# A change to a kernel

A Trainium2 kernel in Tile. Each change is traced through the code before it is run; then its result is given, and at the end why.

## The inputs

From the reference program:

~~~python
D_MODEL = 1024
BATCH = 1
SEQ = 512
DEPTH = 1
POOL_WINDOWS = (2, 4, 8, 16)
N_POOL_GROUPS = len(POOL_WINDOWS)
POOL_WIDTH = D_MODEL // 2
POOL_GROUP = POOL_WIDTH // N_POOL_GROUPS
N_HEADS = 4
HEAD_DIM = D_MODEL // 16
V_HEAD_DIM = 2 * HEAD_DIM
QK_WIDTH = N_HEADS * 2 * HEAD_DIM
ATTN_WIDTH = N_HEADS * V_HEAD_DIM
Q_BLOCK = 128
OFF_POOL = 0
OFF_Q = OFF_POOL + POOL_WIDTH
OFF_K = OFF_Q + QK_WIDTH
OFF_V = OFF_K + QK_WIDTH
OFF_GP = OFF_V + ATTN_WIDTH
OFF_GA = OFF_GP + D_MODEL
IN_WIDTH = OFF_GA + D_MODEL
N_GROUPS = 4
EXPERTS_PER_GROUP = 8
N_EXPERTS = N_GROUPS * EXPERTS_PER_GROUP
TOP_K = 2
D_EXPERT = D_MODEL // 2
ROW_BLOCK = 512
EPS = 1e-6
kernel_name = "hybrid_pool_diffattn_hmoe_block"
_drawn_inputs = setup_inputs
def setup_inputs(seed: int = 0) -> dict:
    key = jax.random.key(seed)
    ks = jax.random.split(key, 24)
    f32 = jnp.float32
    nrm = lambda k, shape, fan: jax.random.normal(k, shape, f32) * (fan ** -0.5)
    gain = lambda k, shape: 1.0 + 0.02 * jax.random.normal(k, shape, f32)
    L = DEPTH
    return {
        "x": jax.random.normal(ks[0], (BATCH, SEQ, D_MODEL), f32),
        "norm1_g": gain(ks[1], (L, D_MODEL)),
        "w_in": nrm(ks[2], (L, D_MODEL, IN_WIDTH), D_MODEL),
        "pool_w": nrm(ks[3], (L, N_POOL_GROUPS, POOL_GROUP, POOL_GROUP), POOL_GROUP),
        "pool_scale": gain(ks[4], (L, POOL_WIDTH)),
        "w_pool_up": nrm(ks[5], (L, POOL_WIDTH, D_MODEL), POOL_WIDTH),
        "q_norm_g": gain(ks[6], (L, HEAD_DIM)),
        "k_norm_g": gain(ks[7], (L, HEAD_DIM)),
        "lambda_q1": 0.1 * jax.random.normal(ks[8], (L, HEAD_DIM), f32),
        "lambda_k1": 0.1 * jax.random.normal(ks[9], (L, HEAD_DIM), f32),
        "lambda_q2": 0.1 * jax.random.normal(ks[10], (L, HEAD_DIM), f32),
        "lambda_k2": 0.1 * jax.random.normal(ks[11], (L, HEAD_DIM), f32),
        "subln_g": gain(ks[12], (L, V_HEAD_DIM)),
        "w_attn_up": nrm(ks[13], (L, ATTN_WIDTH, D_MODEL), ATTN_WIDTH),
        "w_out": nrm(ks[14], (L, D_MODEL, D_MODEL), D_MODEL),
        "norm2_g": gain(ks[15], (L, D_MODEL)),
        "w_router_group": nrm(ks[16], (L, D_MODEL, N_GROUPS), D_MODEL),
        "b_router_group": 0.01 * jax.random.normal(ks[17], (L, N_GROUPS), f32),
        "w_router_expert": nrm(ks[18], (L, D_MODEL, N_EXPERTS), D_MODEL),
        "b_router_expert": 0.01 * jax.random.normal(ks[19], (L, N_EXPERTS), f32),
        "w_expert_gate": nrm(ks[20], (L, N_EXPERTS, D_MODEL, D_EXPERT), D_MODEL),
        "w_expert_up": nrm(ks[21], (L, N_EXPERTS, D_MODEL, D_EXPERT), D_MODEL),
        "w_expert_down": nrm(ks[22], (L, N_EXPERTS, D_EXPERT, D_MODEL), D_EXPERT),
    }
def setup_inputs(seed=0):
    import zlib
    import numpy as np
    out = dict(_drawn_inputs(seed))
    spreads = {}
    factors = {'pool_scale': 11.037,
     'q_norm_g': 3.502,
     'k_norm_g': 5.683,
     'lambda_k1': 8.0,
     'lambda_q2': 8.0,
     'subln_g': 11.306,
     'b_router_group': 20.548,
     'b_router_expert': 16.386,
     'norm2_g': 4.089}
    for name, (base, spread) in spreads.items():
        noise = np.random.default_rng([zlib.crc32(name.encode()), seed]).standard_normal(out[name].shape)
        drawn = base * np.exp(spread * noise) if base else spread * noise
        out[name] = __import__('jax').numpy.asarray(drawn.astype(out[name].dtype))
    for name, factor in factors.items():
        out[name] = (out[name] * factor).astype(out[name].dtype)
    return out
~~~

## The kernel

This version passes the check below. Parts that the changes do not touch are left out, as marked.

~~~python
import math
from contextlib import ExitStack
import concourse.bass as bass
import concourse.tile as tile
from concourse import mybir
from concourse.bass import ds
from concourse._compat import with_exitstack
F32 = mybir.dt.float32
F32R = mybir.dt.float32r
BF16 = mybir.dt.bfloat16
I32 = mybir.dt.int32
AF = mybir.ActivationFunctionType
OP = mybir.AluOpType
AX = mybir.AxisListType
ET = mybir.EngineType
SEQ, D = 512, 1024
NT, ND = SEQ // 128, D // 128
H, HD = 4, 64
POOL_W = (2, 4, 8, 16)
OFF_POOL, OFF_Q, OFF_K, OFF_V, OFF_GP, OFF_GA = 0, 512, 1024, 1536, 2048, 3072
NG, EPG, NE = 4, 8, 32
DE = 512
CAP = 64
NOV = 16
EPS = 1e-6
LAM_INIT = 0.8 - 0.6 * math.exp(-0.3 * 0)
NEG = -1.0e30
NBIG = 21
NSM = 9
@with_exitstack
def hybrid_block_kernel(
    ctx: ExitStack,
    tc: tile.TileContext,
    x: bass.AP,
    norm1_g: bass.AP,
    w_in: bass.AP,
    pool_w: bass.AP,
    pool_scale: bass.AP,
    w_pool_up: bass.AP,
# ... lines 40 to 57 left out
):
# ... lines 59 to 61 left out
    w_in, w_pool_up, w_attn_up, w_out = w_in[0], w_pool_up[0], w_attn_up[0], w_out[0]
    w_gate, w_up, w_down = w_gate[0], w_up[0], w_down[0]
    const = ctx.enter_context(tc.tile_pool(name="const", bufs=1))
    tiny = ctx.enter_context(tc.tile_pool(name="tiny", bufs=3))
    big = ctx.enter_context(tc.tile_pool(name="big", bufs=NBIG))
    sm = ctx.enter_context(tc.tile_pool(name="sm", bufs=NSM))
    psum = ctx.enter_context(tc.tile_pool(name="psum", bufs=8, space=bass.MemoryType.PSUM))
    ctx.enter_context(tc.manual_schedule())
    names = iter(range(10 ** 6))
    def S(shape, dt=F32, name="s"):
        return big.tile(shape, dt, tag="S", name=f"{name}{next(names)}")
    def T(name="t"):
        return sm.tile([128, 528], F32, tag="T", name=f"{name}{next(names)}")
    def bank(name="b", shape=(128, 512)):
        return psum.tile(list(shape), F32, tag="B", name=f"{name}{next(names)}")
    def small(shape, tag, dt=F32, bufs=3):
        return tiny.tile(shape, dt, tag=tag, name=f"{tag}{next(names)}", bufs=bufs)
    mm = nc.tensor.matmul
    tt = nc.vector.tensor_tensor
    ts = nc.vector.tensor_scalar
    stt = nc.vector.scalar_tensor_tensor
    def f(ap):
        return ap.bitcast(F32)
    xt = [S([128, 2, D], name="x") for _ in range(2)]
    def x_tile(t):
        return xt[t // 2][:, t % 2, :]
    def load_x(t):
        nc.sync.dma_start(x_tile(t), x_rows[t * 128:(t + 1) * 128, :])
    def bcast(ap, n):
        return bass.AP(tensor=ap.tensor, offset=ap.offset, ap=[[0, 128], [1, n]])
    def load_piece(w, k0, c0):
        st = S([128, 4, 512], name="w")
        nc.sync.dma_start(st, w[k0 * 128:(k0 + 4) * 128, c0:c0 + 512].rearrange("(k p) c -> p k c", p=128))
        return st
    def split_piece(st):
        hi = S([128, 4, 512], F32R, name="wh")
        nc.scalar.copy(hi, st)
        lo = S([128, 4, 512], F32R, name="wl")
        tt(lo, st, f(hi), op=OP.subtract)
        return hi, lo
    pieces = []
    for c0 in (OFF_Q, OFF_K, OFF_V, OFF_POOL, OFF_GP, OFF_GP + 512, OFF_GA):
        pieces += [(w_in, 0, c0), (w_in, 4, c0)]
    pieces += [(w_pool_up, 0, 0), (w_pool_up, 0, 512), (w_attn_up, 0, 0)]
    pieces += [(w_in, 0, OFF_GA + 512), (w_in, 4, OFF_GA + 512), (w_attn_up, 0, 512)]
    pieces += [(w_out, 0, 0), (w_out, 4, 0), (w_out, 0, 512), (w_out, 4, 512)]
    staged, ready = {}, {}
    n_loaded = [0]
    def stage_next():
        i = n_loaded[0]
        if i < len(pieces):
            staged[i] = load_piece(*pieces[i])
            n_loaded[0] += 1
    def make_ready(i):
        if i < len(pieces) and i not in ready:
            ready[i] = split_piece(staged.pop(i))
    for t in range(NT):
        load_x(t)
        if t == 0:
            g1 = S([128, 2, D], name="g1")[:, 0, :]
            nc.sync.dma_start(g1, bcast(norm1_g, D))
    stage_next()
    stage_next()
    jp = const.tile([128, 128], F32, name="jp")
    nc.gpsimd.iota(jp, pattern=[[1, 128]], base=0, channel_multiplier=-1, allow_small_or_imprecise_dtypes=True)
    ident = const.tile([128, 128], F32, name="ident")
    ts(ident, jp, 0.0, None, op0=OP.is_equal)
    mhalf = const.tile([128, 8], F32, name="mhalf")
    nc.gpsimd.memset(mhalf, -0.5)
    def rsqrt(r, ms):
        nc.gpsimd.tensor_tensor(r, ms, mhalf[:, :ms.shape[-1]], op=OP.pow)
    qk_g = const.tile([128, 2], F32, name="qk_g")
    lam_v = const.tile([128, 4, HD], F32, name="lam_v")
    cols = const.tile([128, 8], F32, name="cols")
    wgrp = S([128, 4, 4, 128], name="wgrp")
    wr = const.tile([128, ND, NG + NE], F32, name="wr")
    br = const.tile([128, NG + NE], F32, name="br")
    def load_consts():
        for i, g in enumerate((q_norm_g, k_norm_g)):
            for m in range(2):
                nc.gpsimd.dma_start(qk_g[m * 64:(m + 1) * 64, i:i + 1],
                                    bass.AP(tensor=g.tensor, offset=g.offset, ap=[[1, 64], [1, 1]]))
        for i, v in enumerate((lambda_q1, lambda_k1, lambda_q2, lambda_k2)):
            nc.gpsimd.dma_start(lam_v[:, i, :], bcast(v, HD))
        nc.gpsimd.dma_start(cols[:, 0:4], bass.AP(tensor=pool_scale.tensor, offset=pool_scale.offset,
                                                  ap=[[1, 128], [128, 4]]))
        nc.gpsimd.dma_start(cols[:, 4:5], bass.AP(tensor=subln_g.tensor, offset=subln_g.offset,
                                                  ap=[[1, 128], [1, 1]]))
        nc.gpsimd.dma_start(wgrp[:, 0], pool_w[0].rearrange("g c d -> c g d"))
        nc.gpsimd.dma_start(wr[:, :, :NG], w_rg[0].rearrange("(p j) n -> p j n", j=ND))
        nc.gpsimd.dma_start(wr[:, :, NG:], w_re[0].rearrange("(p j) n -> p j n", j=ND))
        nc.gpsimd.dma_start(br[:, :NG], bcast(b_rg, NG))
        nc.gpsimd.dma_start(br[:, NG:], bcast(b_re, NE))
    load_consts()
    bias4 = S([128, H, SEQ], name="bias")
    rc = const.tile([128, 16], F32, name="rc")
    neglam = const.tile([128, 1], F32, name="neglam")
    def late_consts():
        dist = T("dist")
        nc.gpsimd.iota(dist[:, :SEQ], pattern=[[-1, SEQ]], base=SEQ - 128, channel_multiplier=1,
                       allow_small_or_imprecise_dtypes=True)
        for h in range(H):
            nc.gpsimd.tensor_scalar(bias4[:, h, :], dist[:, :SEQ], -(2.0 ** (-8.0 * (h + 1) / H)), None, op0=OP.mult)
            nc.gpsimd.affine_select(bias4[:, h, :], bias4[:, h, :], pattern=[[-1, SEQ]], base=SEQ - 128,
                                    channel_multiplier=1, compare_op=OP.is_ge, fill=NEG)
        nc.gpsimd.iota(rc, pattern=[[1, 16]], base=1, channel_multiplier=0, allow_small_or_imprecise_dtypes=True)
        nc.vector.reciprocal(rc, rc)
        ts(qk_g[:, 0:1], qk_g[:, 0:1], HD ** -0.5, None, op0=OP.mult)
        ts(cols[:, 4:5], cols[:, 4:5], 1.0 - LAM_INIT, None, op0=OP.mult)
        lsum = const.tile([128, 2], F32, name="lsum")
        lscr = const.tile([128, HD], F32, name="lscr")
        for i in range(2):
            stt(lscr, lam_v[:, 2 * i, :], 1.0, lam_v[:, 2 * i + 1, :], op0=OP.mult, op1=OP.mult,
                accum_out=lsum[:, i:i + 1])
        nc.scalar.activation(lsum, lsum, AF.Exp)
        stt(neglam, lsum[:, 1:2], -LAM_INIT, lsum[:, 0:1], op0=OP.add, op1=OP.subtract)
    hT = [(S([128, 4, SEQ], F32R, name="hTh"), S([128, 4, SEQ], F32R, name="hTl")) for _ in range(2)]
    rst = const.tile([128, NT], F32, name="rst")
    def h_norm(t):
        xn = S([128, 2, D], name="xn")
        ss = small([128, 1], "ss")
        nc.scalar.activation(xn[:, 1, :], x_tile(t), AF.Square, accum_out=ss)
        ms = small([128, 1], "ms")
        ts(ms, ss, 1.0 / D, EPS, op0=OP.mult, op1=OP.add)
        rsqrt(rst[:, t:t + 1], ms)
        stt(xn[:, 0, :], x_tile(t), rst[:, t:t + 1], g1, op0=OP.mult, op1=OP.mult)
        return xn
    def h_transpose(t, xn):
        for half in range(2):
            p = bank("tx", (128, 4, 128))
            for j in range(4):
                c = half * 4 + j
                nc.tensor.transpose(p[:, j, :], xn[:, 0, c * 128:(c + 1) * 128], ident)
            hi, lo = hT[half]
            s = slice(t * 128, (t + 1) * 128)
            nc.scalar.copy(hi[:, :, s], p)
            tt(lo[:, :, s], p, f(hi[:, :, s]), op=OP.subtract)
    def tok_unit(b, i, kh, t, src, first, last):
        whi, wlo = ready[i]
        ahi, alo = src[kh]
        s = slice(t * 128, (t + 1) * 128)
        for k in range(4):
            mm(b, ahi[:, k, s], whi[:, k, :], start=first and k == 0, stop=False)
            mm(b, ahi[:, k, s], wlo[:, k, :], start=False, stop=False)
            mm(b, alo[:, k, s], whi[:, k, :], start=False, stop=last and k == 3)
    def ch_unit(b, i, blk, src, first, last):
        whi, wlo = ready[i]
        ahi, alo = src
        s = slice(blk * 128, (blk + 1) * 128)
        for k in range(4):
            mm(b, whi[:, k, s], ahi[:, k, :], start=first and k == 0, stop=False)
            mm(b, whi[:, k, s], alo[:, k, :], start=False, stop=False)
            mm(b, wlo[:, k, s], ahi[:, k, :], start=False, stop=last and k == 3)
    qT = S([128, H, SEQ], name="qT")
    kT = S([128, H, SEQ], name="kT")
    vv = S([128, NT, SEQ], name="v")
    def qk_norm(b):
        qs = T("qs")
        sq = T("sq")
        nc.scalar.activation(sq[:, :512], b, AF.Square)
        nc.scalar.copy(qs[:, :512], b)
        ms = small([128, 8], "ms8")
        nc.vector.tensor_reduce(ms, sq[:, :512].rearrange("p (a b) -> p a b", b=HD), axis=AX.X, op=OP.add)
        ts(ms, ms, 1.0 / HD, EPS, op0=OP.mult, op1=OP.add)
        r = small([128, 8], "r8")
        rsqrt(r, ms)
        q3 = qs[:, :512].rearrange("p (a b) -> p a b", b=HD)
        tt(q3, q3, r[:, :, None].to_broadcast([128, 8, HD]), op=OP.mult)
        return qs
    def qk_transpose(qs, which, t):
        p = bank("tq", (128, 4, 128))
        for h in range(H):
            nc.tensor.transpose(p[:, h, :], qs[:, h * 128:(h + 1) * 128], ident)
        dst = (qT, kT)[which]
        nc.scalar.mul(dst[:, :, t * 128:(t + 1) * 128], p, qk_g[:, which:which + 1])
    oT = (S([128, H, SEQ], F32R, name="oTh"), S([128, H, SEQ], F32R, name="oTl"))
    def attention():
        st = {}
        def scores(c):
# ... lines 241 to 330 left out
    def pool_group(g, b):
        w = POOL_W[g]
        PAD = 16
        u = T("u")
        nc.gpsimd.memset(u[:, :PAD], 0.0)
        nc.scalar.copy(u[:, PAD:], b)
        s = u
        k = 1
        while k < w:
            n = T("us")
            nc.gpsimd.memset(n[:, :PAD], 0.0)
            nc.gpsimd.tensor_tensor(n[:, PAD:], s[:, PAD:], s[:, PAD - k:PAD + SEQ - k], op=OP.add)
            s = n
            k *= 2
        d = T("ud")
        stt(d[:, w:SEQ], s[:, PAD + w:], 1.0 / w, u[:, PAD + w:], op0=OP.mult, op1=OP.subtract)
        tt(d[:, :w], s[:, PAD:PAD + w], rc[:, :w], op=OP.mult)
        tt(d[:, :w], d[:, :w], u[:, PAD:PAD + w], op=OP.subtract)
        yield
        p = bank("y")
        mm(p, wgrp[:, 0, g, :], d[:, :SEQ], start=True, stop=True)
        nc.scalar.mul(yT[0][:, g, :], p, cols[:, g:g + 1])
        stt(yT[1][:, g, :], p, cols[:, g:g + 1], f(yT[0][:, g, :]), op0=OP.mult, op1=OP.subtract)
        yield
    late_done = [False]
    bg = []
    def step():
        while bg:
            try:
                next(bg[0])
                return
            except StopIteration:
                bg.pop(0)
    def feed(i):
        stage_next()
        make_ready(i + 1)
    xn = h_norm(0)
    xns = [xn]
    make_ready(0)
    bq = [bank("q") for _ in range(NT)]
    h_transpose(0, xns[0])
    xns.append(h_norm(1))
    for t in range(NT):
        if t + 1 < NT:
            h_transpose(t + 1, xns[t + 1])
        if t + 2 < NT:
            xns.append(h_norm(t + 2))
        tok_unit(bq[t], 0, 0, t, hT, True, False)
    late_consts()
    stage_next()
    make_ready(1)
    pend = []
    def flush_qk(n):
        while len(pend) > n:
            qk_transpose(*pend.pop(0))
    for t in range(NT):
        tok_unit(bq[t], 1, 1, t, hT, False, True)
        if t == 1:
            stage_next()
            make_ready(2)
        flush_qk(1)
        pend.append((qk_norm(bq[t]), 0, t))
    bk = [bank("k") for _ in range(NT)]
    for kh in range(2):
        i = 2 + kh
        for t in range(NT):
            tok_unit(bk[t], i, kh, t, hT, kh == 0, kh == 1)
            if t == 1:
                stage_next()
                make_ready(i + 1)
            flush_qk(1)
            if kh == 1:
                pend.append((qk_norm(bk[t]), 1, t))
    bv = [bank("v") for _ in range(NT)]
    for kh in range(2):
        i = 4 + kh
        for t in range(NT):
            tok_unit(bv[t], i, kh, t, hT, kh == 0, kh == 1)
            if t == 1:
                stage_next()
                make_ready(i + 1)
            flush_qk(0)
            if kh == 1:
                nc.scalar.copy(vv[:, t, :], bv[t])
    att = attention()
    unit_no = [0]
    def between():
        unit_no[0] += 1
        if unit_no[0] % 2 == 0:
            for _ in att:
                break
        else:
            step()
    def ch_group(i0, src2, evac):
        bs = [bank("g") for _ in range(4)]
        for kh in range(len(src2)):
            i = i0 + kh
            for blk in range(4):
                ch_unit(bs[blk], i, blk, src2[kh], kh == 0, kh == len(src2) - 1)
                if blk == 1:
                    stage_next()
                    make_ready(i + 1)
                if kh == len(src2) - 1:
                    evac(blk, bs[blk])
                between()
    def evac_u(g, b):
        gen = pool_group(g, b)
        next(gen)
        bg.append(gen)
    ch_group(6, hT, evac_u)
    gate_raw = {}
    def evac_gate(n):
        gate_raw[n] = S([128, 4, SEQ], name="gate")
        def go(blk, b):
            nc.scalar.copy(gate_raw[n][:, blk, :], b)
        return go
    ch_group(8, hT, evac_gate(0))
    ch_group(10, hT, evac_gate(1))
    ch_group(12, hT, evac_gate(2))
    for _ in att:
        pass
    while bg:
        step()
    def sigmoid(n, blk=None):
        ap = gate_raw[n] if blk is None else gate_raw[n][:, blk, :]
        nc.scalar.activation(ap, ap, AF.Sigmoid)
    merged = [(S([128, 4, SEQ], F32R, name="mh"), S([128, 4, SEQ], F32R, name="ml")) for _ in range(2)]
    def evac_pool(n):
        def go(blk, b):
            tt(gate_raw[n][:, blk, :], b, gate_raw[n][:, blk, :], op=OP.mult)
        return go
    def evac_attn(n):
        def go(blk, b):
            m = T("m")[:, :SEQ]
            tt(m, b, gate_raw[2 + n][:, blk, :], op=OP.mult)
            tt(m, m, gate_raw[n][:, blk, :], op=OP.add)
            hi, lo = merged[n]
            nc.scalar.copy(hi[:, blk, :], m)
            tt(lo[:, blk, :], m, f(hi[:, blk, :]), op=OP.subtract)
        return go
    sigmoid(0)
    ch_group(14, [yT], evac_pool(0))
    sigmoid(1)
    ch_group(15, [yT], evac_pool(1))
    sigmoid(2)
    ch_group(16, [oT], evac_attn(0))
    gate_raw[3] = S([128, 4, SEQ], name="gate")
    acc = [S([128, 2, D], name="acc") for _ in range(2)]
    def acc_t(t):
        return acc[t // 2][:, t % 2, :]
    for t in range(2):
        nc.sync.dma_start(acc[t], x_rows[t * 256:(t + 1) * 256, :].rearrange("(t p) d -> p t d", p=128))
    def evac_ga1(blk, b):
        nc.scalar.activation(gate_raw[3][:, blk, :], b, AF.Sigmoid)
    ch_group(17, hT, evac_ga1)
    ch_group(19, [oT], evac_attn(1))
    g2 = S([128, 2, D], name="g2")[:, 0, :]
    nc.sync.dma_start(g2, bcast(norm2_g, D))
    ew = {}
    order = []
    for e in range(0, NE, 2):
        for w in "gu":
            for half in range(2):
                for par in range(2):
                    order.append((w, e + par, half))
        for half in range(2):
            for par in range(2):
                order.append(("d", e + par, half))
    e_next = [0]
    def expert_ap(w, e, half):
        e = ds(e, 1) if isinstance(e, int) else e
        if w == "d":
            return w_down[e].rearrange("e (p j) n -> p (e j) n", j=4)[:, 2 * half:2 * half + 2, :]
        src = w_gate if w == "g" else w_up
        return src[e].rearrange("e (p j) n -> p (e j) n", j=8)[:, 4 * half:4 * half + 4, :]
    def prefetch(n):
        for _ in range(n):
            if e_next[0] < len(order):
                key = order[e_next[0]]
                e_next[0] += 1
                st = S([128, 2, 1024] if key[0] == "d" else [128, 4, 512], name="e")
                nc.sync.dma_start(st, expert_ap(*key))
                ew[key] = st
    hn = [(S([128, 2, ND, 128], F32R, name="hnh"), S([128, 2, ND, 128], F32R, name="hnl")) for _ in range(2)]
    iota_e = const.tile([128, NE], F32, name="iota_e")
    nc.gpsimd.iota(iota_e, pattern=[[-1, NE]], base=NE, channel_multiplier=0, allow_small_or_imprecise_dtypes=True)
    slot1 = const.tile([128, CAP], F32, name="slot1")
    nc.gpsimd.iota(slot1, pattern=[[1, CAP]], base=1, channel_multiplier=0, allow_small_or_imprecise_dtypes=True)
    ones_b = const.tile([128, 128], BF16, name="ones_b")
    nc.gpsimd.memset(ones_b, 1.0)
    tri = const.tile([128, 128], BF16, name="tri")
    ts(tri, jp, 0.0, None, op0=OP.is_gt)
    A_b = const.tile([128, NT, NE], BF16, name="A_b")
    R1 = const.tile([128, NT, NE], F32, name="R1")
    Wst = const.tile([128, NT, NE, 2], F32R, name="Wst")
    def hn_norm(t):
        a = acc_t(t)
        ss = small([128, 1], "ss")
        scr = S([128, ND, 128], name="hscr")
        nc.scalar.activation(scr.rearrange("p a b -> p (a b)"), a, AF.Square, accum_out=ss)
        ms = small([128, 1], "ms")
        ts(ms, ss, 1.0 / D, EPS, op0=OP.mult, op1=OP.add)
        r = small([128, 1], "r2")
        rsqrt(r, ms)
        stt(scr, a.rearrange("p (q j) -> p j q", j=ND), r, g2.rearrange("p (q j) -> p j q", j=ND),
            op0=OP.mult, op1=OP.mult)
        return scr
    def hn_split(t, scr):
        hi, lo = hn[t // 2]
        nc.scalar.copy(hi[:, t % 2], scr)
        nc.gpsimd.tensor_tensor(lo[:, t % 2], scr, f(hi[:, t % 2]), op=OP.subtract)
    def router(t, scr):
        hnT = S([128, ND, 128], name="hnT")
        for half in range(2):
            p = bank("th", (128, 4, 128))
            for j in range(4):
                nc.tensor.transpose(p[:, j, :], scr[:, half * 4 + j, :], ident)
            (nc.scalar.copy if half else nc.vector.tensor_copy)(hnT[:, half * 4:half * 4 + 4, :], p)
        lgp = bank("lg")
        for j in range(ND):
            mm(lgp[:, :NG + NE], hnT[:, j, :], wr[:, j, :], start=j == 0, stop=j == ND - 1)
        lg = small([128, NG + NE], "lg")
        tt(lg, lgp[:, :NG + NE], br, op=OP.add)
        mg = small([128, 1], "mg")
        nc.vector.tensor_reduce(mg, lg[:, :NG], axis=AX.X, op=OP.max)
        cand = small([128, NE], "cand")
        best = small([128, 1], "best")
        stt(cand[:, :NG], lg[:, :NG], mg, iota_e[:, :NG], op0=OP.is_equal, op1=OP.mult)
        nc.vector.tensor_reduce(best, cand[:, :NG], axis=AX.X, op=OP.max)
        pen = small([128, NG], "pen")
        ts(pen, iota_e[:, :NG], best, NEG, op0=OP.not_equal, op1=OP.mult)
        le = small([128, NG, EPG], "le")
        tt(le, lg[:, NG:].rearrange("p (g e) -> p g e", e=EPG), pen[:, :, None].to_broadcast([128, NG, EPG]),
           op=OP.add)
        le = le.rearrange("p g e -> p (g e)")
        m1 = small([128, 1], "m1")
        nc.vector.tensor_reduce(m1, le, axis=AX.X, op=OP.max)
        c1 = small([128, NE], "c1")
        b1 = small([128, 1], "b1")
        stt(c1, le, m1, iota_e, op0=OP.is_equal, op1=OP.mult)
        nc.vector.tensor_reduce(b1, c1, axis=AX.X, op=OP.max)
        o1 = small([128, NE], "o1")
        ts(o1, iota_e, b1, None, op0=OP.is_equal)
        le2 = small([128, NE], "le2")
        stt(le2, o1, 2.0 * NEG, le, op0=OP.mult, op1=OP.add)
        m2 = small([128, 1], "m2")
        nc.vector.tensor_reduce(m2, le2, axis=AX.X, op=OP.max)
        c2 = small([128, NE], "c2")
        b2 = small([128, 1], "b2")
        stt(c2, le2, m2, iota_e, op0=OP.is_equal, op1=OP.mult)
        nc.vector.tensor_reduce(b2, c2, axis=AX.X, op=OP.max)
        o2 = small([128, NE], "o2")
        ts(o2, iota_e, b2, None, op0=OP.is_equal)
        tt(A_b[:, t, :], o1, o2, op=OP.add)
        rk = bank("rk")
        for s in range(t):
            mm(rk[:, :NE], ones_b, A_b[:, s, :], start=s == 0, stop=False)
        mm(rk[:, :NE], tri, A_b[:, t, :], start=t == 0, stop=True)
        stt(R1[:, t, :], rk[:, :NE], 1.0, A_b[:, t, :], op0=OP.add, op1=OP.mult)
        return lg, le, mg, m1, m2, o1, o2
    def weights(t, vals):
        lg, le, mg, m1, m2, o1, o2 = vals
        nm = small([128, 2], "nm")
        ts(nm[:, 0:1], mg, -1.0, None, op0=OP.mult)
        ts(nm[:, 1:2], m1, -1.0, None, op0=OP.mult)
        ex = small([128, NG + NE], "ex")
        sums = small([128, 2], "sums")
        pv = small([128, 2], "pv")
        nc.scalar.activation(ex[:, :NG], lg[:, :NG], AF.Exp, bias=nm[:, 0:1], accum_out=sums[:, 0:1])
        nc.scalar.activation(ex[:, NG:], le, AF.Exp, bias=nm[:, 1:2], accum_out=sums[:, 1:2])
        nc.scalar.activation(pv[:, 0:1], m1, AF.Exp, bias=nm[:, 1:2])
        nc.scalar.activation(pv[:, 1:2], m2, AF.Exp, bias=nm[:, 1:2])
        rs = small([128, 2], "rs")
        nc.vector.reciprocal(rs, sums)
        pp = small([128, 2], "pp")
        ps = small([128, 1], "ps")
        ts(pp, pv, rs[:, 1:2], None, op0=OP.mult)
        tt(ps, pp[:, 0:1], pp[:, 1:2], op=OP.add)
        rp = small([128, 1], "rp")
        nc.vector.reciprocal(rp, ps)
        ts(pp, pp, rs[:, 0:1], rp, op0=OP.mult, op1=OP.mult)
        wt = small([128, NE], "wt")
        ts(wt, o1, pp[:, 0:1], None, op0=OP.mult)
        stt(wt, o2, pp[:, 1:2], wt, op0=OP.mult, op1=OP.add)
        nc.vector.tensor_copy(Wst[:, t, :, 0], wt)
        tt(Wst[:, t, :, 1], wt, f(Wst[:, t, :, 0]), op=OP.subtract)
    scrs = {}
    for half in range(2):
        bo = [bank("wo") for _ in range(NT)]
        for kh in range(2):
            i = 20 + 2 * half + kh
            for t in range(NT):
                tok_unit(bo[t], i, kh, t, merged, kh == 0, kh == 1)
                if t == 1:
                    stage_next()
                    make_ready(i + 1)
                if kh == 1:
                    a = acc_t(t)[:, half * 512:(half + 1) * 512]
                    tt(a, bo[t], a, op=OP.add)
                    if half == 1:
                        scrs[t] = hn_norm(t)
                        if t > 0:
                            vals = router(t - 1, scrs[t - 1])
                            hn_split(t - 1, scrs[t - 1])
                            weights(t - 1, vals)
    prefetch(10)
    hn_split(NT - 1, scrs[NT - 1])
    vals = router(NT - 1, scrs[NT - 1])
    weights(NT - 1, vals)
    def make_P(e, ne, n_slot, col, sl):
        P = S([128, NT, ne, n_slot], F32R, name="P")
        for t in range(NT):
            tt(P[:, t], sl[:, None, :].to_broadcast([128, ne, n_slot]),
               col[:, t, :, None].to_broadcast([128, ne, n_slot]), op=OP.is_equal)
        return P
    def gather(P, n):
        xT = S([128, ND, n], name="xT")
        per = 512 // n
        Pf = P.rearrange("p t e s -> p t (e s)")
        for j0 in range(0, ND, per):
            b = bank("xg", (128, per, n))
            for j in range(per):
                for t in range(NT):
                    hi, lo = hn[t // 2]
                    mm(b[:, j, :], hi[:, t % 2, j0 + j, :], Pf[:, t, :], start=t == 0, stop=False)
                    mm(b[:, j, :], lo[:, t % 2, j0 + j, :], Pf[:, t, :], start=False, stop=t == NT - 1)
            nc.scalar.copy(xT[:, j0:j0 + per, :], b)
        return xT
    def scatter_mats(Pp, np_, e0, w):
# ... lines 660 to 662 left out
        PT = T("PT")[:, :SEQ].bitcast(F32R)
# ... lines 664 to 671 left out
        for par in range(ne):
# ... lines 673 to 677 left out
        for half in range(2):
# ... lines 679 to 683 left out
    def ffn_h(bg_, bu, np_):
        sg = T("sg")[:, :512]
        nc.scalar.activation(sg[:np_], bg_[:np_], AF.Silu)
        h = T("h")[:, :512].rearrange("p (j q) -> p j q", j=4)
        tt(h[:np_], bu[:np_].rearrange("p (q j) -> p j q", j=4), sg[:np_].rearrange("p (q j) -> p j q", j=4),
           op=OP.mult)
        return h
    def ffn_hT(h, np_):
        b = bank("ht", (128, 4, 128))
        for j in range(4):
            nc.tensor.transpose(b[:, j, :np_], h[:np_, j, :], ident[:np_, :np_])
        hTt = T("hT")[:, :512].rearrange("p (j q) -> p j q", j=4)
        nc.vector.tensor_copy(hTt[:, :, :np_], b[:, :, :np_])
        return hTt
# ... lines 698 to 706 left out
    def y_split(ys, wv, np_):
# ... lines 708 to 712 left out
        return yhl
    def scatter(PT, yhl, np_, done=None):
        for t in range(NT):
            for dh in range(2):
# ... lines 717 to 724 left out
    def take(w, e):
        return [[ew.pop((w, e + par, half)) for par in range(2)] for half in range(2)]
    groups = {}
    def prep_group(g):
        P = make_P(4 * g, 4, CAP, R1[:, :, 4 * g:4 * g + 4], slot1)
        groups[g] = (P, gather(P, 4 * CAP))
    prep_group(0)
    prev = None
    def store(t):
        nc.sync.dma_start(out_rows[t * 128:(t + 1) * 128, :], acc_t(t))
    cnt = bank("cnt")
    for t in range(NT):
        mm(cnt[:, :NE], ones_b, A_b[:, t, :], start=t == 0, stop=t == NT - 1)
    nb = const.tile([128, NE], F32, name="nb")
    ts(nb, cnt[:, :NE], float(CAP), None, op0=OP.is_gt)
    for b in range(2, SEQ // CAP):
        stt(nb, cnt[:, :NE], float(b * CAP), nb, op0=OP.is_gt, op1=OP.add)
    end = const.tile([128, 2, NE], F32, name="end")
# ... lines 743 to 748 left out
    iota_o = const.tile([128, NOV], F32, name="iota_o")
    nc.gpsimd.iota(iota_o, pattern=[[1, NOV]], base=0, channel_multiplier=0, allow_small_or_imprecise_dtypes=True)
    before = const.tile([128, NOV, NE], F32, name="before")
    tt(before, end[:, cur, None, :].to_broadcast([128, NOV, NE]), iota_o[:, :, None].to_broadcast([128, NOV, NE]),
       op=OP.is_le)
    ov = const.tile([128, NOV + 1], F32, name="ov")
# ... lines 755 to 757 left out
    ov_i = const.tile([128, NOV + 1], I32, name="ov_i")
    nc.vector.tensor_copy(ov_i, ov)
    tt(before, before, nb[:, None, :].to_broadcast([128, NOV, NE]), op=OP.mult)
    offs = const.tile([128, NOV], F32, name="offs")
    nc.vector.tensor_reduce(offs, before, axis=AX.X, op=OP.add)
    tt(offs, iota_o, offs, op=OP.subtract)
    ts(offs, offs, 1.0, float(CAP), op0=OP.add, op1=OP.mult)
# ... lines 765 to 768 left out
        c0 = (p % 2) * 2 * CAP
# ... lines 770 to 790 left out
    with tc.For_i(0, n_over, 1) as i:
# ... lines 792 to 803 left out
        P = make_P(0, 1, CAP, rcol[:, :, None], slot1)
# ... lines 805 to 814 left out
_INS = ['x', 'norm1_g', 'w_in', 'pool_w', 'pool_scale', 'w_pool_up', 'q_norm_g', 'k_norm_g', 'lambda_q1', 'lambda_k1',
        'lambda_q2', 'lambda_k2', 'subln_g', 'w_attn_up', 'w_out', 'norm2_g', 'w_router_group', 'b_router_group',
        'w_router_expert', 'b_router_expert', 'w_expert_gate', 'w_expert_up', 'w_expert_down']
_OUTS = [((1, 512, 1024), 'float32')]
def kernel(**inputs):
# ... lines 820 to 824 left out
    for name in _INS:
        a = _np.ascontiguousarray(inputs[name])
        arrays[f"in_{name}_dram"] = a
        args.append(nc.dram_tensor(f"in_{name}_dram", a.shape, mybir.dt.from_np(a.dtype), kind="ExternalInput").ap())
    for i, (shape, dtype) in enumerate(_OUTS):
        args.append(nc.dram_tensor(f"out_{i}_dram", shape, mybir.dt.float32, kind="ExternalOutput").ap())
# ... lines 831 to 835 left out
~~~

## The check

Each version is built for the chip and then run in the instruction-level simulator with its race detector on. The run must end, and the outputs must be finite and agree with the reference within bounds. A version can fail by a data race, a semaphore race, a deadlock, NaN or inf, wrong values, a read of memory that it has not written, or a refusal by the build. The simulator fills memory that was never written with NaN and refuses most reads of bytes that still belong to an earlier tile. Tile gives a tile its slot at its first write; tiles of one tag take their slots in the order in which the code first writes them, while other ready work may be reordered; a deadlock over slots is found when the kernel is built.

## Change 1, to the kernel above

~~~diff
--- before.py
+++ after.py
@@ -27,6 +27,7 @@
 NEG = -1.0e30
 NBIG = 21
 NSM = 9
+LEAD = 6
 @with_exitstack
 def hybrid_block_kernel(
     ctx: ExitStack,
@@ -89,39 +90,55 @@
         nc.sync.dma_start(x_tile(t), x_rows[t * 128:(t + 1) * 128, :])
     def bcast(ap, n):
         return bass.AP(tensor=ap.tensor, offset=ap.offset, ap=[[0, 128], [1, n]])
-    def load_piece(w, k0, c0):
-        st = S([128, 4, 512], name="w")
-        nc.sync.dma_start(st, w[k0 * 128:(k0 + 4) * 128, c0:c0 + 512].rearrange("(k p) c -> p k c", p=128))
-        return st
-    def split_piece(st):
-        hi = S([128, 4, 512], F32R, name="wh")
-        nc.scalar.copy(hi, st)
-        lo = S([128, 4, 512], F32R, name="wl")
-        tt(lo, st, f(hi), op=OP.subtract)
-        return hi, lo
     pieces = []
     for c0 in (OFF_Q, OFF_K, OFF_V, OFF_POOL, OFF_GP, OFF_GP + 512, OFF_GA):
         pieces += [(w_in, 0, c0), (w_in, 4, c0)]
     pieces += [(w_pool_up, 0, 0), (w_pool_up, 0, 512), (w_attn_up, 0, 0)]
     pieces += [(w_in, 0, OFF_GA + 512), (w_in, 4, OFF_GA + 512), (w_attn_up, 0, 512)]
-    pieces += [(w_out, 0, 0), (w_out, 4, 0), (w_out, 0, 512), (w_out, 4, 512)]
+    N_GEMM = len(pieces)
+    pieces += [(w_out, k, None) for k in range(0, ND, 2)]
     staged, ready = {}, {}
-    n_loaded = [0]
-    def stage_next():
-        i = n_loaded[0]
-        if i < len(pieces):
-            staged[i] = load_piece(*pieces[i])
+    n_loaded, n_split = [0], [0]
+    def stage_to(n):
+        while n_loaded[0] < min(n, len(pieces)):
+            i = n_loaded[0]
+            w, k0, c0 = pieces[i]
+            if c0 is None:
+                st = S([128, 2, D], name="w")
+                nc.sync.dma_start(st, w[k0 * 128:(k0 + 2) * 128, :].rearrange("(k p) c -> p k c", p=128))
+            else:
+                st = S([128, 4, 512], name="w")
+                nc.sync.dma_start(st, w[k0 * 128:(k0 + 4) * 128, c0:c0 + 512].rearrange("(k p) c -> p k c", p=128))
+            staged[i] = st
             n_loaded[0] += 1
-    def make_ready(i):
-        if i < len(pieces) and i not in ready:
-            ready[i] = split_piece(staged.pop(i))
-    for t in range(NT):
+    def split_to(n):
+        while n_split[0] < min(n, 4 * len(pieces)):
+            i, c = divmod(n_split[0], 4)
+            wide = pieces[i][2] is None
+            if c == 0:
+                stage_to(i + 1)
+                shape = [128, 2, ND, 128] if wide else [128, 4, 512]
+                ready[i] = (S(shape, F32R, name="wh"), S(shape, F32R, name="wl"))
+            hi, lo = ready[i]
+            if wide:
+                k, hf = divmod(c, 2)
+                src = staged[i][:, k, :].rearrange("p (q j) -> p j q", j=ND)[:, hf * 4:hf * 4 + 4, :]
+                hi, lo = hi[:, k, hf * 4:hf * 4 + 4, :], lo[:, k, hf * 4:hf * 4 + 4, :]
+            else:
+                src, hi, lo = staged[i][:, c, :], hi[:, c, :], lo[:, c, :]
+            nc.scalar.copy(hi, src)
+            tt(lo, src, f(hi), op=OP.subtract)
+            if c == 3:
+                del staged[i]
+                stage_to(i + 3)
+            n_split[0] += 1
+    load_x(0)
+    g1 = S([128, 2, D], name="g1")[:, 0, :]
+    nc.sync.dma_start(g1, bcast(norm1_g, D))
+    stage_to(1)
+    for t in range(1, NT):
         load_x(t)
-        if t == 0:
-            g1 = S([128, 2, D], name="g1")[:, 0, :]
-            nc.sync.dma_start(g1, bcast(norm1_g, D))
-    stage_next()
-    stage_next()
+    stage_to(2)
     jp = const.tile([128, 128], F32, name="jp")
     nc.gpsimd.iota(jp, pattern=[[1, 128]], base=0, channel_multiplier=-1, allow_small_or_imprecise_dtypes=True)
     ident = const.tile([128, 128], F32, name="ident")
@@ -136,35 +153,33 @@
     wgrp = S([128, 4, 4, 128], name="wgrp")
     wr = const.tile([128, ND, NG + NE], F32, name="wr")
     br = const.tile([128, NG + NE], F32, name="br")
-    def load_consts():
-        for i, g in enumerate((q_norm_g, k_norm_g)):
-            for m in range(2):
-                nc.gpsimd.dma_start(qk_g[m * 64:(m + 1) * 64, i:i + 1],
-                                    bass.AP(tensor=g.tensor, offset=g.offset, ap=[[1, 64], [1, 1]]))
-        for i, v in enumerate((lambda_q1, lambda_k1, lambda_q2, lambda_k2)):
-            nc.gpsimd.dma_start(lam_v[:, i, :], bcast(v, HD))
-        nc.gpsimd.dma_start(cols[:, 0:4], bass.AP(tensor=pool_scale.tensor, offset=pool_scale.offset,
-                                                  ap=[[1, 128], [128, 4]]))
-        nc.gpsimd.dma_start(cols[:, 4:5], bass.AP(tensor=subln_g.tensor, offset=subln_g.offset,
-                                                  ap=[[1, 128], [1, 1]]))
-        nc.gpsimd.dma_start(wgrp[:, 0], pool_w[0].rearrange("g c d -> c g d"))
-        nc.gpsimd.dma_start(wr[:, :, :NG], w_rg[0].rearrange("(p j) n -> p j n", j=ND))
-        nc.gpsimd.dma_start(wr[:, :, NG:], w_re[0].rearrange("(p j) n -> p j n", j=ND))
-        nc.gpsimd.dma_start(br[:, :NG], bcast(b_rg, NG))
-        nc.gpsimd.dma_start(br[:, NG:], bcast(b_re, NE))
-    load_consts()
+    for i, g in enumerate((q_norm_g, k_norm_g)):
+        for m in range(2):
+            nc.sync.dma_start(qk_g[m * 64:(m + 1) * 64, i:i + 1],
+                              bass.AP(tensor=g.tensor, offset=g.offset, ap=[[1, 64], [1, 1]]))
+    stage_to(4)
+    for i, v in enumerate((lambda_q1, lambda_k1, lambda_q2, lambda_k2)):
+        nc.sync.dma_start(lam_v[:, i, :], bcast(v, HD))
+    nc.sync.dma_start(cols[:, 0:4], bass.AP(tensor=pool_scale.tensor, offset=pool_scale.offset,
+                                            ap=[[1, 128], [128, 4]]))
+    nc.sync.dma_start(cols[:, 4:5], bass.AP(tensor=subln_g.tensor, offset=subln_g.offset, ap=[[1, 128], [1, 1]]))
+    nc.sync.dma_start(wgrp[:, 0], pool_w[0].rearrange("g c d -> c g d"))
+    nc.sync.dma_start(wr[:, :, :NG], w_rg[0].rearrange("(p j) n -> p j n", j=ND))
+    nc.sync.dma_start(wr[:, :, NG:], w_re[0].rearrange("(p j) n -> p j n", j=ND))
+    nc.sync.dma_start(br[:, :NG], bcast(b_rg, NG))
+    nc.sync.dma_start(br[:, NG:], bcast(b_re, NE))
     bias4 = S([128, H, SEQ], name="bias")
     rc = const.tile([128, 16], F32, name="rc")
     neglam = const.tile([128, 1], F32, name="neglam")
+    dist = T("dist")[:, :SEQ]
+    nc.gpsimd.iota(dist, pattern=[[-1, SEQ]], base=SEQ - 128, channel_multiplier=1,
+                   allow_small_or_imprecise_dtypes=True)
+    nc.gpsimd.affine_select(dist, dist, pattern=[[-1, SEQ]], base=SEQ - 128, channel_multiplier=1,
+                            compare_op=OP.is_ge, fill=-NEG)
+    nc.gpsimd.iota(rc, pattern=[[1, 16]], base=1, channel_multiplier=0, allow_small_or_imprecise_dtypes=True)
     def late_consts():
-        dist = T("dist")
-        nc.gpsimd.iota(dist[:, :SEQ], pattern=[[-1, SEQ]], base=SEQ - 128, channel_multiplier=1,
-                       allow_small_or_imprecise_dtypes=True)
         for h in range(H):
-            nc.gpsimd.tensor_scalar(bias4[:, h, :], dist[:, :SEQ], -(2.0 ** (-8.0 * (h + 1) / H)), None, op0=OP.mult)
-            nc.gpsimd.affine_select(bias4[:, h, :], bias4[:, h, :], pattern=[[-1, SEQ]], base=SEQ - 128,
-                                    channel_multiplier=1, compare_op=OP.is_ge, fill=NEG)
-        nc.gpsimd.iota(rc, pattern=[[1, 16]], base=1, channel_multiplier=0, allow_small_or_imprecise_dtypes=True)
+            ts(bias4[:, h, :], dist, -(2.0 ** (-8.0 * (h + 1) / H)), None, op0=OP.mult)
         nc.vector.reciprocal(rc, rc)
         ts(qk_g[:, 0:1], qk_g[:, 0:1], HD ** -0.5, None, op0=OP.mult)
         ts(cols[:, 4:5], cols[:, 4:5], 1.0 - LAM_INIT, None, op0=OP.mult)
@@ -352,21 +367,22 @@
         nc.scalar.mul(yT[0][:, g, :], p, cols[:, g:g + 1])
         stt(yT[1][:, g, :], p, cols[:, g:g + 1], f(yT[0][:, g, :]), op0=OP.mult, op1=OP.subtract)
         yield
-    late_done = [False]
-    bg = []
-    def step():
-        while bg:
-            try:
-                next(bg[0])
-                return
-            except StopIteration:
-                bg.pop(0)
-    def feed(i):
-        stage_next()
-        make_ready(i + 1)
-    xn = h_norm(0)
-    xns = [xn]
-    make_ready(0)
+    tasks = []
+    unit_no = [0]
+    def tick():
+        unit_no[0] += 1
+        u = unit_no[0]
+        extra = max(0, u - 4 * (N_GEMM - 2)) if u < 4 * N_GEMM else 8
+        split_to(u + LEAD + extra)
+        due = [x for x in tasks if x[0] <= u]
+        for x in due:
+            tasks.remove(x)
+        for x in due:
+            x[1]()
+    def after(n, fn):
+        tasks.append((unit_no[0] + n, fn))
+    xns = [h_norm(0)]
+    split_to(4)
     bq = [bank("q") for _ in range(NT)]
     h_transpose(0, xns[0])
     xns.append(h_norm(1))
@@ -376,67 +392,51 @@
         if t + 2 < NT:
             xns.append(h_norm(t + 2))
         tok_unit(bq[t], 0, 0, t, hT, True, False)
+        unit_no[0] += 1
+        if t >= 1:
+            split_to(4 + 2 * t - 1)
     late_consts()
-    stage_next()
-    make_ready(1)
-    pend = []
-    def flush_qk(n):
-        while len(pend) > n:
-            qk_transpose(*pend.pop(0))
+    split_to(8)
+    def qk_done(b, which, t):
+        qs = qk_norm(b)
+        after(2, lambda: qk_transpose(qs, which, t))
     for t in range(NT):
         tok_unit(bq[t], 1, 1, t, hT, False, True)
-        if t == 1:
-            stage_next()
-            make_ready(2)
-        flush_qk(1)
-        pend.append((qk_norm(bq[t]), 0, t))
+        qk_done(bq[t], 0, t)
+        tick()
     bk = [bank("k") for _ in range(NT)]
     for kh in range(2):
-        i = 2 + kh
         for t in range(NT):
-            tok_unit(bk[t], i, kh, t, hT, kh == 0, kh == 1)
-            if t == 1:
-                stage_next()
-                make_ready(i + 1)
-            flush_qk(1)
+            tok_unit(bk[t], 2 + kh, kh, t, hT, kh == 0, kh == 1)
             if kh == 1:
-                pend.append((qk_norm(bk[t]), 1, t))
+                qk_done(bk[t], 1, t)
+            tick()
+    att = attention()
+    def att_step():
+        for _ in att:
+            after(2, att_step)
+            break
+    after(3, att_step)
     bv = [bank("v") for _ in range(NT)]
     for kh in range(2):
-        i = 4 + kh
         for t in range(NT):
-            tok_unit(bv[t], i, kh, t, hT, kh == 0, kh == 1)
-            if t == 1:
-                stage_next()
-                make_ready(i + 1)
-            flush_qk(0)
+            tok_unit(bv[t], 4 + kh, kh, t, hT, kh == 0, kh == 1)
             if kh == 1:
                 nc.scalar.copy(vv[:, t, :], bv[t])
-    att = attention()
-    unit_no = [0]
-    def between():
-        unit_no[0] += 1
-        if unit_no[0] % 2 == 0:
-            for _ in att:
-                break
-        else:
-            step()
+            tick()
     def ch_group(i0, src2, evac):
         bs = [bank("g") for _ in range(4)]
         for kh in range(len(src2)):
             i = i0 + kh
             for blk in range(4):
                 ch_unit(bs[blk], i, blk, src2[kh], kh == 0, kh == len(src2) - 1)
-                if blk == 1:
-                    stage_next()
-                    make_ready(i + 1)
                 if kh == len(src2) - 1:
                     evac(blk, bs[blk])
-                between()
+                tick()
     def evac_u(g, b):
         gen = pool_group(g, b)
         next(gen)
-        bg.append(gen)
+        after(5, lambda: next(gen))
     ch_group(6, hT, evac_u)
     gate_raw = {}
     def evac_gate(n):
@@ -447,13 +447,9 @@
     ch_group(8, hT, evac_gate(0))
     ch_group(10, hT, evac_gate(1))
     ch_group(12, hT, evac_gate(2))
-    for _ in att:
-        pass
-    while bg:
-        step()
-    def sigmoid(n, blk=None):
-        ap = gate_raw[n] if blk is None else gate_raw[n][:, blk, :]
-        nc.scalar.activation(ap, ap, AF.Sigmoid)
+    def sigmoid(n):
+        for blk in range(4):
+            nc.scalar.activation(gate_raw[n][:, blk, :], gate_raw[n][:, blk, :], AF.Sigmoid)
     merged = [(S([128, 4, SEQ], F32R, name="mh"), S([128, 4, SEQ], F32R, name="ml")) for _ in range(2)]
     def evac_pool(n):
         def go(blk, b):
@@ -472,30 +468,30 @@
     ch_group(14, [yT], evac_pool(0))
     sigmoid(1)
     ch_group(15, [yT], evac_pool(1))
+    for _ in att:
+        pass
     sigmoid(2)
     ch_group(16, [oT], evac_attn(0))
     gate_raw[3] = S([128, 4, SEQ], name="gate")
+    def evac_ga1(blk, b):
+        nc.scalar.activation(gate_raw[3][:, blk, :], b, AF.Sigmoid)
+    ch_group(17, hT, evac_ga1)
+    stage_to(len(pieces))
     acc = [S([128, 2, D], name="acc") for _ in range(2)]
     def acc_t(t):
         return acc[t // 2][:, t % 2, :]
     for t in range(2):
         nc.sync.dma_start(acc[t], x_rows[t * 256:(t + 1) * 256, :].rearrange("(t p) d -> p t d", p=128))
-    def evac_ga1(blk, b):
-        nc.scalar.activation(gate_raw[3][:, blk, :], b, AF.Sigmoid)
-    ch_group(17, hT, evac_ga1)
-    ch_group(19, [oT], evac_attn(1))
     g2 = S([128, 2, D], name="g2")[:, 0, :]
     nc.sync.dma_start(g2, bcast(norm2_g, D))
+    ch_group(19, [oT], evac_attn(1))
     ew = {}
     order = []
     for e in range(0, NE, 2):
-        for w in "gu":
+        for w in "gud":
             for half in range(2):
                 for par in range(2):
                     order.append((w, e + par, half))
-        for half in range(2):
-            for par in range(2):
-                order.append(("d", e + par, half))
     e_next = [0]
     def expert_ap(w, e, half):
         e = ds(e, 1) if isinstance(e, int) else e
@@ -523,34 +519,51 @@
     A_b = const.tile([128, NT, NE], BF16, name="A_b")
     R1 = const.tile([128, NT, NE], F32, name="R1")
     Wst = const.tile([128, NT, NE, 2], F32R, name="Wst")
-    def hn_norm(t):
-        a = acc_t(t)
-        ss = small([128, 1], "ss")
-        scr = S([128, ND, 128], name="hscr")
-        nc.scalar.activation(scr.rearrange("p a b -> p (a b)"), a, AF.Square, accum_out=ss)
+    xg = {}
+    sel = {}
+    def x2_half(t, hf, b):
+        if t % 2 == 0 and hf == 0:
+            xg[t // 2] = S([128, 2, ND, 128], name="xg")
+        jj = slice(hf * 4, hf * 4 + 4)
+        a = acc_t(t).rearrange("p (q j) -> p j q", j=ND)[:, jj, :]
+        b3 = b.rearrange("p (j q) -> p j q", j=4)
+        tt(a, b3, a, op=OP.add)
+        v = xg[t // 2][:, t % 2, jj, :]
+        tt(v, a, g2.rearrange("p (q j) -> p j q", j=ND)[:, jj, :], op=OP.mult)
+        if hf == 0:
+            sel[t] = {"ss": small([128, 2], "ss2")}
+        nc.scalar.activation(T("sq2")[:, :512].rearrange("p (j q) -> p j q", j=4), a, AF.Square,
+                             accum_out=sel[t]["ss"][:, hf:hf + 1])
+    def x2_rstd(t):
+        ss = sel[t]["ss"]
         ms = small([128, 1], "ms")
-        ts(ms, ss, 1.0 / D, EPS, op0=OP.mult, op1=OP.add)
-        r = small([128, 1], "r2")
-        rsqrt(r, ms)
-        stt(scr, a.rearrange("p (q j) -> p j q", j=ND), r, g2.rearrange("p (q j) -> p j q", j=ND),
-            op0=OP.mult, op1=OP.mult)
-        return scr
-    def hn_split(t, scr):
+        tt(ms, ss[:, 0:1], ss[:, 1:2], op=OP.add)
+        ts(ms, ms, 1.0 / D, EPS, op0=OP.mult, op1=OP.add)
+        sel[t]["r"] = small([128, 1], "r2")
+        rsqrt(sel[t]["r"], ms)
+    def hn_split(t):
         hi, lo = hn[t // 2]
-        nc.scalar.copy(hi[:, t % 2], scr)
-        nc.gpsimd.tensor_tensor(lo[:, t % 2], scr, f(hi[:, t % 2]), op=OP.subtract)
-    def router(t, scr):
-        hnT = S([128, ND, 128], name="hnT")
-        for half in range(2):
-            p = bank("th", (128, 4, 128))
-            for j in range(4):
-                nc.tensor.transpose(p[:, j, :], scr[:, half * 4 + j, :], ident)
-            (nc.scalar.copy if half else nc.vector.tensor_copy)(hnT[:, half * 4:half * 4 + 4, :], p)
-        lgp = bank("lg")
-        for j in range(ND):
-            mm(lgp[:, :NG + NE], hnT[:, j, :], wr[:, j, :], start=j == 0, stop=j == ND - 1)
+        src = xg[t // 2][:, t % 2]
+        nc.scalar.mul(hi[:, t % 2], src, sel[t]["r"])
+        for hf in range(2):
+            jj = slice(hf * 4, hf * 4 + 4)
+            stt(lo[:, t % 2, jj], src[:, jj], sel[t]["r"], f(hi[:, t % 2, jj]), op0=OP.mult, op1=OP.subtract)
+    def rt_transpose(t, hf):
+        if hf == 0:
+            sel[t]["T"] = S([128, ND, 128], name="xgT")
+        p = bank("th", (128, 4, 128))
+        for j in range(4):
+            nc.tensor.transpose(p[:, j, :], xg[t // 2][:, t % 2, hf * 4 + j, :], ident)
+        nc.scalar.copy(sel[t]["T"][:, hf * 4:hf * 4 + 4, :], p)
+    def rt_logits(t, hf):
+        if hf == 0:
+            sel[t]["lgp"] = bank("lg")
+        for j in range(hf * 4, hf * 4 + 4):
+            mm(sel[t]["lgp"][:, :NG + NE], sel[t]["T"][:, j, :], wr[:, j, :], start=j == 0, stop=j == ND - 1)
+    def rt_select(t):
+        q = sel[t]
         lg = small([128, NG + NE], "lg")
-        tt(lg, lgp[:, :NG + NE], br, op=OP.add)
+        stt(lg, q.pop("lgp")[:, :NG + NE], q["r"], br, op0=OP.mult, op1=OP.add)
         mg = small([128, 1], "mg")
         nc.vector.tensor_reduce(mg, lg[:, :NG], axis=AX.X, op=OP.max)
         cand = small([128, NE], "cand")
@@ -582,14 +595,15 @@
         o2 = small([128, NE], "o2")
         ts(o2, iota_e, b2, None, op0=OP.is_equal)
         tt(A_b[:, t, :], o1, o2, op=OP.add)
+        q["v"] = (lg, le, mg, m1, m2, o1, o2)
+    def rt_rank(t):
         rk = bank("rk")
         for s in range(t):
             mm(rk[:, :NE], ones_b, A_b[:, s, :], start=s == 0, stop=False)
         mm(rk[:, :NE], tri, A_b[:, t, :], start=t == 0, stop=True)
         stt(R1[:, t, :], rk[:, :NE], 1.0, A_b[:, t, :], op0=OP.add, op1=OP.mult)
-        return lg, le, mg, m1, m2, o1, o2
-    def weights(t, vals):
-        lg, le, mg, m1, m2, o1, o2 = vals
+    def rt_weights(t):
+        lg, le, mg, m1, m2, o1, o2 = sel[t]["v"]
         nm = small([128, 2], "nm")
         ts(nm[:, 0:1], mg, -1.0, None, op0=OP.mult)
         ts(nm[:, 1:2], m1, -1.0, None, op0=OP.mult)
@@ -614,29 +628,47 @@
         stt(wt, o2, pp[:, 1:2], wt, op0=OP.mult, op1=OP.add)
         nc.vector.tensor_copy(Wst[:, t, :, 0], wt)
         tt(Wst[:, t, :, 1], wt, f(Wst[:, t, :, 0]), op=OP.subtract)
-    scrs = {}
-    for half in range(2):
-        bo = [bank("wo") for _ in range(NT)]
-        for kh in range(2):
-            i = 20 + 2 * half + kh
-            for t in range(NT):
-                tok_unit(bo[t], i, kh, t, merged, kh == 0, kh == 1)
-                if t == 1:
-                    stage_next()
-                    make_ready(i + 1)
-                if kh == 1:
-                    a = acc_t(t)[:, half * 512:(half + 1) * 512]
-                    tt(a, bo[t], a, op=OP.add)
-                    if half == 1:
-                        scrs[t] = hn_norm(t)
-                        if t > 0:
-                            vals = router(t - 1, scrs[t - 1])
-                            hn_split(t - 1, scrs[t - 1])
-                            weights(t - 1, vals)
-    prefetch(10)
-    hn_split(NT - 1, scrs[NT - 1])
-    vals = router(NT - 1, scrs[NT - 1])
-    weights(NT - 1, vals)
+    def out_unit(b, t, hf, kq):
+        s = slice(t * 128, (t + 1) * 128)
+        ahi, alo = merged[kq]
+        for k in range(4):
+            whi, wlo = ready[N_GEMM + 2 * kq + k // 2]
+            wh = whi[:, k % 2, hf * 4:hf * 4 + 4, :].rearrange("p j q -> p (j q)")
+            wl = wlo[:, k % 2, hf * 4:hf * 4 + 4, :].rearrange("p j q -> p (j q)")
+            first, last = kq == 0 and k == 0, kq == 1 and k == 3
+            mm(b, ahi[:, k, s], wh, start=first, stop=False)
+            mm(b, ahi[:, k, s], wl, start=False, stop=False)
+            mm(b, alo[:, k, s], wh, start=False, stop=last)
+    PRE = {}
+    for t in range(NT):
+        for hf in range(2):
+            b = bank("wo")
+            for kq in range(2):
+                out_unit(b, t, hf, kq)
+                if kq == 1:
+                    x2_half(t, hf, b)
+                    if hf == 1:
+                        x2_rstd(t)
+                    if t < NT - 1 or hf == 0:
+                        after(1, lambda t=t, hf=hf: rt_transpose(t, hf))
+                        after(2, lambda t=t, hf=hf: rt_logits(t, hf))
+                        if hf == 1:
+                            after(2, lambda t=t: rt_select(t))
+                            after(2, lambda t=t: hn_split(t))
+                            after(4, lambda t=t: rt_rank(t))
+                            after(4, lambda t=t: rt_weights(t))
+                tick()
+        if t == 0:
+            prefetch(14)
+    t = NT - 1
+    rt_transpose(t, 1)
+    rt_logits(t, 1)
+    rt_select(t)
+    rt_rank(t)
+    hn_split(t)
+    rt_weights(t)
+    for x in tasks:
+        x[1]()
     def make_P(e, ne, n_slot, col, sl):
         P = S([128, NT, ne, n_slot], F32R, name="P")
         for t in range(NT):
~~~

### Trace

1. The diff, hunk by hunk.
- `LEAD = 6`: new constant.
- `stage_to`/`split_to` replace the piece loader. Splits go in quarters, the four `w_out` pieces become `[128, 2, D]` with permuted columns, and the load order changes. Tag S.
- Constants move from gpsimd DMA to sync DMA. `stage_to(4)` comes early. `dist` (tag T) and `rc` are written at the top, and the mask fill becomes `-NEG`.
- `tick`/`after` replace `step`, `feed` and `pend`.
- q/k transposes are deferred by 2 ticks. Attention starts before the v loop, and pool second halves are deferred by 5. Tags T and B.
- The drain of `att` moves later, and `sigmoid` runs per block.
- `stage_to(len(pieces))` and `g2` now come ahead of `ch_group(19, ...)`, and `acc` moves behind `ch_group(17, ...)`.
- `order` is rewritten.
- `xg`, `x2_half`, `x2_rstd` and the `rt_*` functions replace the norm and router.
- `out_unit` loop, `prefetch(14)` after t = 0, and the tail.

2. Splits against use. Unit u+1 uses piece u//4 and needs 4(u//4+1) quarters.
- Piece 0: `split_to(4)`. Piece 1: `split_to(8)`.
- After tick u, `split_to(u + 6 + extra)` has run. At u = 8 that gives 14 ≥ 12, and in general u+6 ≥ u+4.
- N_GEMM = 14+3+3 = 20. At u = 73..79, extra is 1..7, giving 80, 82, ..., 92. At u = 80 the target is 94.
- `out_unit` with kq = 0 needs pieces 20 and 21 (88 quarters). After tick 81 the target is 95, clipped at 96.
- `out_unit(b, 0, 0, 1)` runs after tick 81 and reads pieces 22 and 23, with hf = 0.
- Piece 23 holds quarters 92..95, with `k, hf = divmod(c, 2)`. 95 quarters done means c = 0, 1, 2, that is (k0,hf0), (k0,hf1), (k1,hf0).
- hf = 0 needs c = 0 and c = 2, both written. Quarter c = 3 is written at tick 82, before hf = 1 starts. No unwritten read.

3. Column permutation.
- `hi[:, k, j, q]` holds `w[row, q*8+j]`. The bank column is (j−4hf)·128+q.
- `x2_half` views `b` as `p (j q)` and `acc` as `p (q j) -> p j q`. Both name column q·8+j.
- The row is piece `2*kq + k // 2`, which starts at k0 = 4kq + 2(k//2), plus `k % 2`. That is block 4kq+k, which matches `merged[kq][:, k]`.
- Logits become r·(x·g2·wr)+br, the same as normalising first. `hn_split` multiplies by r.

4. Mask. The fill 1e30 times slopes −2⁻² to −2⁻⁸ gives −2.5e29 to −3.9e27, finite and large enough to vanish in exp. `dist` holds one T slot until `late_consts`, which precedes the first `qk_norm`.

5. Attention timing.
- `att` is created at unit 16. Steps fire at ticks 19, 21, 23, 25 and so on.
- The kT transposes are due at 14, 15, 16 and 17, so all precede tick 19.
- `vv[:, t]` is written before ticks 21, 22, 23 and 24. Step 1 precedes every `vv` write, step 2 follows t = 0, and step 3 follows t = 2.
- Which step first reads `vv` is decided inside `attention`, which is left out. The same holds for its use of B banks beside the four `bv` banks.

6. Task timing in the out loop.
- For (t, 0), `rt_transpose` fires at the tick right after kq = 1 and `rt_logits` one tick later.
- For (t, 1), the list order is logits, select, split, so `lgp` is complete before `q.pop("lgp")`.
- For t = 2 the tasks are added at unit 91: select at 93, rank and weights at 95.
- For (3, 0) the tasks are added at 93 and due at 94 and 95. The last tick is 96, so the tail finds `T` and `lgp` set.
- Live banks are wo, th, lg and rk, well under 8. Small tags keep at most two live tiles out of 3 bufs.

7. S slots at `prefetch(14)`. It is traced after tick 84, and 21 slots are available.
- Live with readers still to come: `merged` 4, ready pieces 20–23 at 2 each = 8, `acc` 2, `g2` 1, `xg[0]` 1, `xgT` of t = 0 1. That makes 17.
- The four staged pieces, `gate_raw`, `oT` and `hT` have all their readers earlier, so they free.
- `hn` is not yet written. `hn_split(0)` is due at 83+2 = 85, after the prefetch.
- Expert tiles 1–4 take the 4 free slots. Tile 5 needs a release.
- `xgT(0)` frees after `rt_logits(0, 1)`, which needs no new S slot, so tile 5 can take that slot.
- Tile 6 needs another release.
  - `merged` and the ready pieces are read up to `out_unit(b, 3, 1, 1)`.
  - `g2` is read up to `x2_half(3, 1)`.
  - `acc` is read up to the store.
  - `xg[0]` is read up to `hn_split(1)`, which writes `hn[0]`.

8. Does the stall close into a cycle? S tiles are first written in code order, so `hn[0]` (tick 85), `xgT(1)` (tick 86) and `xg[1]` (t = 2) all wait behind the 14 expert tiles.
- Suppose TensorE is free to reorder. The question is whether it can finish every `out_unit` and release 12 slots.
- The wo banks of t = 0 and t = 1 are evacuated into `xg[0]`.
- The banks of t = 2 and t = 3 are first read by `tt(a, b3, a, op=OP.add)`, which needs no S slot, so bank release alone does not block.
- Tag B is also first written in code order. `th(1,0)`, at tick 86, is released only by `nc.scalar.copy` into `xgT(1)`, which is blocked.
- `lg(1)` is first written at tick 87 by a matmul that reads `xgT(1)`.
- The wo bank of (2, 0) is first written after tick 88, so it comes behind `lg(1)`.
- The chain: expert tile 6 waits on a release of `merged` or a ready piece, which waits on `out_unit` for t = 2 and 3, which waits on the `lg(1)` write, which waits on the `xgT(1)` write, which waits on expert tiles 6–14. The cycle holds without any appeal to queue order.

9. Check against the passing code. There `prefetch(10)` follows the whole out loop. Live are `acc` 2, `hn` 4, one `scr`, `hnT`, and later P and xT, about 10. Adding 10 gives 20 ≤ 21, consistent with NBIG. The new place needs 17+14 = 31.

10. Earlier S pressure. At `stage_to(4)` the live tiles are xt 2, g1, 4 staged and wgrp. Later come hT 4, two xn, two ready pairs and bias, about 19. At tick 72–80 the live tiles are oT 2, merged 4, gates 2, piece 19 2, acc 2, g2, staged 4 and new pairs that replace staged ones. This is tight, and any shortage there would show as the same kind of failure.

11. Remaining places.
- The sync DMAs are fp32 to fp32 with no cast. By the Trainium skill page "DMA: Bandwidth & Descriptors", plain copies are legal from that queue.
- `stt` in `rt_select` has one PSUM tensor input.
- The `"gud"` order equals the old list.
- The pool tasks are due at 33–36, long before `ch_group(14, [yT], ...)`.

12. Weighing. The slot cycle of steps 7–8 follows from printed lines and holds on every schedule. It is found at build time, before a simulator run could meet the possible early read of `vv` in step 5. The forecast is a deadlock over S slots caused by `prefetch(14)` at t = 0.

Verdict before the run: it deadlocks (chance of passing: 5 in 100).

### Result

The version deadlocked.

~~~text
DeadlockException: Deadlock detected!
Tile e451_2421 (needed by I-2422, InstDMACopy from kernel.py::508) is waiting for a slot of tag 'S' of pool 'big' (bufs=21); all of that tag's slots are held by acc415_2211, acc416_2212, e446_2411, e447_2413, e448_2415, e449_2417, e450_2419, g2417_2215, mh365_1814, mh367_1816, ml366_1815, ml368_1817, wh409_2165, wh412_2203, wh424_2259, wh428_2303, wl410_2166, wl413_2204, wl425_2260, wl429_2304, xg435_2351.
If the tiles on a line above must be live at the same time, raise bufs= for their tag or give some of them another tag.
  line 863, in kernel: with tile.TileContext(nc) as tc:
~~~

## Trying a fix

Steps 7–8 found it: `prefetch(14)` makes I-2422 wait for the sixth tile, e451, while five expert tiles and those steps' 16 long-lived tiles hold all 21. The loop alone peaks at 21, so prefetch must follow it; 14+`acc` 2+`hn` 4+`P`+`xT` is 22, hence 10.

~~~diff
--- before.py
+++ after.py
@@ -659,6 +659,5 @@
                             after(4, lambda t=t: rt_weights(t))
                 tick()
-        if t == 0:
-            prefetch(14)
+    prefetch(10)
     t = NT - 1
     rt_transpose(t, 1)
~~~

The loop peaks at `xgT` of t = 3: `merged` 4, pieces 8, `acc` 2, `g2`, `xg[1]`, `hn` 4 and `xgT` make exactly 21. After it 8 tiles stay, so 10 expert tiles reach 18, and the left-out expert loop starts with its former count. The main risk is a hidden second fault: an early `vv` read or bank use in the left-out attention code. Chance of passing: 80 in 100.

The patched version passed the check.

The run confirms that no S cycle remains; the patched version was not run on a chip. The patch cures the fault but gives up the early prefetch: its overlap with the out loop and four of 14 tiles. "must follow it" is too strong: after tick 94 the loop first writes no S tile. "hence 10" does not follow: that sum allows 13. Neither the place nor the count was tested alone.

## Why change 1 failed

The rule comes from the code and the message: tag S has `NBIG` slots, given at first write in code order and freed after the last reader. A prefetch may therefore wait for a release only if that release needs no S tile first written after it. Before the change, `prefetch(10)` followed every reader of `merged` and the `w_out` pairs, so its tiles could hold up none of those readers.

On a chip. The build stops while the instructions are being ordered, so no program exists and nothing reaches a chip.

The trace in hindsight. Step 7 decided it by its slot count, and step 8 closed the cycle from printed lines; its chain holds. One detail of step 8 is wrong: the wo banks of t = 0 and t = 1 are not evacuated into `xg[0]`. Their only reader is `tt(a, b3, a, op=OP.add)`, which writes `acc`, and `xg[0]` is made from that. Step 1 says that attention starts before the v loop, but only the generator is made there. Its first step fires at tick 19, inside that loop, as step 5 has it. Step 10 has wrong details.

Step 5 rested on left-out lines of `attention`. The patched version leaves that timing alone and passes, so the early read of `vv` does not occur in the simulator.

Step 10 used rough counts. It counts `wgrp` as live at `stage_to(4)`, but its first write comes after that call, so it has no slot yet. Its list for ticks 72–80 also leaves out the two `hT[1]` tiles, which `ch_group(17, hT, evac_ga1)` reads up to tick 76. The doubt in that step is settled: the patched version keeps those places and builds.

To carry over. When a prefetch that shares a pool tag is moved earlier, count the tiles of that tag whose readers are still to come, and add the prefetch count. If the sum exceeds bufs, check whether those readers depend on a same-tag tile first written after the prefetch. A sum that fits is not enough: repeat the count at each later first write of the tag, with the prefetched tiles still held. Here four tiles would fit after t = 0 (17+4 = 21), but the loop alone later needs all 21 slots.
